# A change to a kernel

A Trainium2 kernel in Tile. Each change is traced through the code before it is run; then its result is given, and at the end why.

## The inputs

From the reference program:

~~~python
D_MODEL = 1024
BATCH = 1
SEQ = 256
DEPTH = 2
N_MIXERS = 2
N_EVEN = (DEPTH + 1) // 2
N_ODD = DEPTH // 2
ALPHA = (2.0 * DEPTH) ** 0.25
BETA_INIT = (8.0 * DEPTH) ** -0.25
LN_EPS = 1e-5
GDN_K_HEADS = 4
GDN_V_HEADS = 8
GDN_HEAD_K = 128
GDN_HEAD_V = 128
GDN_KDIM = GDN_K_HEADS * GDN_HEAD_K
GDN_VDIM = GDN_V_HEADS * GDN_HEAD_V
GDN_CONV = 4
GDN_CHUNK = 64
GDN_QKV = 2 * GDN_KDIM + GDN_VDIM
GDN_IN = GDN_QKV + GDN_VDIM + 2 * GDN_V_HEADS
GDN_EPS = 1e-6
SWA_Q_HEADS = 16
SWA_KV_HEADS = 2
SWA_GROUP = SWA_Q_HEADS // SWA_KV_HEADS
SWA_HEAD_DIM = 64
SWA_WINDOW = 128
SWA_BLOCK = 128
SWA_QDIM = SWA_Q_HEADS * SWA_HEAD_DIM
SWA_KVDIM = SWA_KV_HEADS * SWA_HEAD_DIM
SWA_IN = SWA_QDIM + 2 * SWA_KVDIM
REL_BUCKETS = 32
REL_MAX_DIST = 128
FFN_DIM = 2816
N_EXPERTS = 8
TOP_K = 2
EXPERT_DIM = 3584
N_HEADS = 8
HEAD_DIM = 128
ATTN_WIDTH = N_HEADS * HEAD_DIM
IDX_HEADS = 16
IDX_DIM = 64
TOPK_MAX = 256
Q_BLOCK = 128
D_RNN = 1408
RNN_BLOCKS = 16
CONV_WIDTH = 4
LRU_C = 8.0
def setup_inputs(seed=0):
    out = dict(first_inputs(seed))
    for name, value in second_inputs(seed + 1).items():
        if name != "x":
            out[name + "_2"] = value
    return out
def setup_inputs(seed=0):
    import zlib
    import numpy as np
    out = dict(_drawn_inputs(seed))
    spreads = {}
    factors = {'a_norm_w': 4.74,
     'b_b_in': 3.161,
     'b_sinks': 3.87,
     'norm_g_2': 3.681,
     'conv_b_2': 3.017,
     'b_rg_2': 8.0,
     'b_ig_2': 8.0,
     'final_g_2': 2.776}
    for name, (base, spread) in spreads.items():
        noise = np.random.default_rng([zlib.crc32(name.encode()), seed]).standard_normal(out[name].shape)
        drawn = base * np.exp(spread * noise) if base else spread * noise
        out[name] = __import__('jax').numpy.asarray(drawn.astype(out[name].dtype))
    for name, factor in factors.items():
        out[name] = (out[name] * factor).astype(out[name].dtype)
    return out
~~~

## The kernel

This version passes the check below. Parts that the changes do not touch are left out, as marked.

~~~python
import math
from contextlib import ExitStack
from itertools import chain, islice
import numpy as np
import concourse.bass as bass
import concourse.bacc as bacc
import concourse.tile as tile
from concourse import mybir
from concourse.masks import make_identity
from concourse.bass_utils import run_bass_kernel_spmd
F32 = mybir.dt.float32
F32R = mybir.dt.float32r
# ... lines 13 to 17 left out
P = 128
T = 256
D = 1024
KB = D // P
ALPHA = 4.0 ** 0.25
NEG = -1.0e30
RAWN = 2048
def dram(ap, offset, dims):
    return bass.AP(tensor=ap.tensor, offset=ap.offset + offset, ap=dims)
# ... lines 27 to 33 stand in the diff
    def __init__(self, ctx, tc, I):
        self.ctx, self.tc, self.nc, self.I = ctx, tc, tc.nc, I
        nc = self.nc
        pool = lambda name, **k: ctx.enter_context(tc.tile_pool(name=name, **k))
        self.const = pool("const", bufs=1)
        self.keep = pool("keep", bufs=1)
        self.small = pool("small", bufs=4)
        self.dpool = pool("dscr", bufs=1, space=bass.MemoryType.DRAM)
# ... lines 42 to 48 stand in the diff
        c = self.const
        self.ident = c.tile([P, P], F32, name="ident")
        make_identity(nc, self.ident)
        self.identR = c.tile([P, P], F32R, name="identR")
        nc.vector.tensor_copy(self.identR, self.ident)
        self.identH = c.tile([P, P], F16, name="identH")
        nc.vector.tensor_copy(self.identH, self.ident)
        self.mhalf = c.tile([P, 1], F32, name="mhalf")
# ... lines 57 to 59 left out
    def open_stream(self, raw, hil, spl=1024):
        cx = ExitStack()
        self.RAW, self.HIL, self.SPLN = raw, hil, spl
        self.stream = cx.enter_context(self.tc.tile_pool(name="stream", bufs=1, side="right", reuse_waits="tile"))
        return cx
# ... lines 65 to 68 left out
        return self.stream.tile([P, RAWN], F32, name="raw", bufs=self.RAW)
    def open_more(self, n):
        self.more, self.loads = n, -1
        self.morep = self.morecx.enter_context(self.tc.tile_pool(name="more", bufs=1, side="right", reuse_waits="tile"))
# ... lines 73 to 75 left out
    def load(self, src, nk, n):
        v = self.raw()[:, : nk * n].rearrange("p (k n) -> p k n", k=nk)
        self.nc.sync.dma_start(v, src.rearrange("(k p) n -> p k n", p=P))
        return v
    def split(self, raw, nk, n, p=P):
        nc = self.nc
        hi = self.stream.tile([P, self.SPLN], F32R, name="whi", bufs=self.HIL)
# ... lines 83 to 85 left out
        self.behind(nc.scalar.copy(hv, raw), self.fence_act)
        i = nc.vector.tensor_tensor(lv, raw, hv.bitcast(F32), op=ALU.subtract)
        self.behind(i, self.fence)
        return hv, lv
    def behind(self, i, other):
        if other is not None:
# ... lines 92 to 102 left out
    def lead(it, n):
        got = []
        for x in it:
            got.append(x)
            if len(got) > n:
                yield got.pop(0)
        yield from got
    def ahead(self, W, c0, n, m, kb=KB):
        key = (W.tensor.name, W.offset, c0)
        got, it = self.pre.setdefault(key, ([], None))
        if it is None:
            it = self.pieces(self.rows(W, c0, n), kb, n)
            self.pre[key] = (got, it)
        got += [next(it) for _ in range(m)]
    def wpieces(self, W, c0, n, kb):
        got, it = self.pre.pop((W.tensor.name, W.offset, c0), ((), None))
        return chain(got, it or self.pieces(self.rows(W, c0, n), kb, n))
    def pieces(self, src, kb, n):
        rk, sk = min(8, RAWN // n), min(8, self.SPLN // n)
        for k0 in range(0, kb, rk):
            nk = min(rk, kb - k0)
            raw = self.load(src(k0, nk), nk, n)
            for j in range(0, nk, sk):
                m = min(sk, nk - j)
                h, l = self.split(raw[:, j:j + m], m, n)
                yield k0 + j, m, h, l
    def rows(self, W, c0, n):
        return lambda k0, nk: W[k0 * P:(k0 + nk) * P, c0:c0 + n]
    def mm3(self, out, lh, ll, rh, rl, start, stop):
        mm = self.nc.tensor.matmul
        mm(out, lh, rh, start=start, stop=False, skip_group_check=True)
        mm(out, lh, rl, start=False, stop=False, skip_group_check=True)
        mm(out, ll, rh, start=False, stop=stop, skip_group_check=True)
    def psw(self):
        return self.pw.tile([P, 512], F32, name="w")
    def psa(self):
        return self.pa.tile([P, 512], F32, name="a")
    def later(self, gen):
        self.queue.append(gen)
# ... lines 142 to 151 left out
        while self.queue and (gen is None or gen in self.queue):
# ... lines 153 to 156 left out
    def all(*gens):
        for gen in gens:
            for _ in gen:
                pass
    @staticmethod
    def weave(a, b, first=0):
        yield from islice(b, first)
        for _ in a:
# ... lines 165 to 168 left out
    def side_step(self):
        self.owed += 1
        if self.side and self.owed >= self.SIDE:
            self.owed = 0
            if next(self.side, "end") == "end":
                self.side = None
    def finish_side(self):
        if self.side:
            for _ in self.side:
                pass
            self.side = None
    def proj_ct(self, *a, **k):
        for _ in self.ct(*a, **k):
            pass
    def proj_tok(self, *a, **k):
        for _ in self.tok(*a, **k):
            pass
    def ct(self, W, c0, ncols, x, evac, kb=KB):
        xh, xl = x
        nb = (ncols + P - 1) // P
        banks = [self.psw() for _ in range((nb + 1) // 2)]
        for k0, nk, h, l in self.wpieces(W, c0, ncols, kb):
            for b in range(nb):
                m = min(P, ncols - b * P)
                o = banks[b // 2][:m, (b % 2) * T:(b % 2) * T + T]
                for k in range(nk):
                    s = slice(b * P, b * P + m)
                    self.mm3(o, h[:, k, s], l[:, k, s], xh[:, k0 + k], xl[:, k0 + k],
                             start=(k0 + k == 0 and b % 2 == 0), stop=(k0 + k == kb - 1))
                yield
        for i, bank in enumerate(banks):
            n = min(2, nb - 2 * i)
            evac(2 * i, n, bank[:, : n * T].rearrange("p (b t) -> p b t", b=n))
    def tok(self, W, c0, ncols, x, evac, kb=KB):
        xh, xl = x
        banks = [self.psw(), self.psw()]
        for k0, nk, h, l in self.wpieces(W, c0, ncols, kb):
            for tb in range(2):
                s = slice(tb * P, tb * P + P)
                for k in range(nk):
                    self.mm3(banks[tb][:, :ncols], xh[:, k0 + k, s], xl[:, k0 + k, s], h[:, k], l[:, k],
                             start=(k0 + k == 0), stop=(k0 + k == kb - 1))
                    yield
        for tb in range(2):
            evac(tb, banks[tb][:, :ncols])
    def tok_first(self, W, c0, ncols, x, evac):
        xh, xl = x
        banks = [self.psw(), self.psw()]
        got = list(self.wpieces(W, c0, ncols, KB))
        for i in range(0, len(got), 2):
            for tb in range(2):
                s = slice(tb * P, tb * P + P)
                for k0, nk, h, l in got[i:i + 2]:
                    for k in range(nk):
                        self.mm3(banks[tb][:, :ncols], xh[:, k0 + k, s], xl[:, k0 + k, s], h[:, k], l[:, k],
                                 start=(k0 + k == 0), stop=(k0 + k == KB - 1))
        for tb in range(2):
            evac(tb, banks[tb][:, :ncols])
    def proj_out(self, W, kb, x, ps=None):
        xh, xl = x
        ps = ps or self.psa
        acc = [[ps() for _ in range(2)] for _ in range(2)]
        def run(piece, tb, cols=(0, 1)):
            k0, nk, h, l = piece
            s = slice(tb * P, tb * P + P)
            for k in range(nk):
                for c in cols:
                    cs = slice(c * 512, c * 512 + 512)
                    self.mm3(acc[tb][c], xh[:, k0 + k, s], xl[:, k0 + k, s], h[:, k, cs], l[:, k, cs],
                             start=(k0 + k == 0), stop=(k0 + k == kb - 1))
        tail = []
        for piece in self.pieces(self.rows(W, 0, D), kb, D):
            run(piece, 0)
            if piece[0] >= kb - (self.HIL - 1) * (self.SPLN // D):
                tail.append(piece)
# ... lines 244 to 251 left out
        return acc
    def to_xT(self, src, xT, tb):
        for half in range(2):
            i = self.to_xT_half(src[:, half * 512:half * 512 + 512], xT, tb, half)
        return i
    def to_xT_half(self, src, xT, tb, half):
        nc = self.nc
        xh, xl = xT
        s = slice(tb * P, tb * P + P)
        p = self.psa()
        for j in range(4):
            nc.tensor.transpose(p[:, j * P:(j + 1) * P], src[:, j * P:(j + 1) * P], self.ident)
        pv = p.rearrange("p (k t) -> p k t", k=4)
        hs = xh[:, half * 4:half * 4 + 4, s]
        self.last_act = nc.scalar.copy(hs, pv)
        return nc.vector.tensor_tensor(xl[:, half * 4:half * 4 + 4, s], pv, hs.bitcast(F32), op=ALU.subtract)
# ... lines 268 to 274 stand in the diff
        return t
    def ln_pool(self):
        self.lncx = ExitStack()
        self.lnp = self.lncx.enter_context(self.tc.tile_pool(name="lnp", bufs=1))
    def ln_params(self, i, j):
        self.gb = [self.bcast_row(self.I[n][i, j], D, n, self.lnp) for n in ("ln_g", "ln_b")]
    def layer_norm(self, acc, xt, want_T=True):
        nc = self.nc
        G, Bb = self.gb
        in_place = acc is None
        xn = xt if in_place else self.new_x()
        xT = self.new_xT() if want_T else None
        half = [slice(c * 512, c * 512 + 512) for c in range(2)]
        for tb in range(2):
            r = xn[:, tb]
            st = self.small.tile([P, 2, 6], F32, name="lnst")
            for c, cs in enumerate(half):
                if not in_place:
                    nc.vector.scalar_tensor_tensor(r[:, cs], xt[:, tb, cs], ALPHA, acc[tb][c], op0=ALU.mult, op1=ALU.add)
                nc.vector.bn_stats(st[:, c], r[:, cs])
            ag = self.small.tile([P, 2], F32, name="lnag")
# ... lines 296 to 299 left out
            for c, cs in enumerate(half):
                nc.vector.scalar_tensor_tensor(r[:, cs], r[:, cs], ag[:, 0:1], G[:, cs], op0=ALU.subtract, op1=ALU.mult)
            for c, cs in enumerate(half):
                last = nc.vector.scalar_tensor_tensor(r[:, cs], r[:, cs], ve[:, 1:2], Bb[:, cs], op0=ALU.mult, op1=ALU.add)
        if want_T:
            for tb in range(2):
                for c, cs in enumerate(half):
                    self.fence = self.to_xT_half(xn[:, tb, cs], xT, tb, c)
                    self.behind(self.fence, last)
        if not in_place:
            self.lncx.close()
        return xn, xT
    def gdn(self, xT):
        nc, I, tc = self.nc, self.I, self.tc
        v = nc.vector
        W = I["a_w_in"][0]
        xh, xl = xT
        N = T + P
        mm = lambda o, a, b, st=True, sp=True: nc.tensor.matmul(o, a, b, start=st, stop=sp, skip_group_check=True)
        flat = lambda t: t.rearrange("p a b -> p (a b)")
        four = lambda t: t.rearrange("p (a b) -> p a b", a=4)
        with ExitStack() as cx:
            g = cx.enter_context(self.tc.tile_pool(name="gdn", bufs=1))
            sm = cx.enter_context(self.tc.tile_pool(name="gdns", bufs=2))
# ... lines 324 to 328 left out
            nc.scalar.dma_start(par[:64], dram(I["a_conv_w"], 0, [[P, 64], [1, P]]))
            pp = self.psa()
            nc.tensor.transpose(pp[:, :64], par[:64], self.ident[:64, :64])
            cw = g.tile([P, 4, 16], F32, name="cw")
            v.tensor_copy(flat(cw), pp[:, :64])
            al = self.bcast_row(I["a_a_log"], 8, "al", g)
            dtb = self.bcast_row(I["a_dt_bias"], 8, "dtb", g)
            nw = self.bcast_row(I["a_norm_w"], P, "nw", g)
# ... lines 337 to 354 left out
            cols = {"k0": 512, "v0": 1024, "v1": 1536, "z0": 2048, "z1": 2560, "q0": 0}
            pieces = self.lead(chain(*(self.pieces(self.rows(W, cols[o], 512), KB, 512) for o in ("k0",) + self.ORD)), self.LEAD)
# ... lines 357 to 361 left out
            def post_step():
                if post and next(post[0], "end") == "end":
                    post.pop(0)
            def ct(after):
                banks = [self.psw(), self.psw()]
                for k0, nk, h, l in islice(pieces, KB // 2):
                    for b in range(4):
                        for k in range(nk):
                            c = slice(b * P, b * P + P)
                            self.mm3(banks[b // 2][:, (b % 2) * T:(b % 2) * T + T], h[:, k, c], l[:, k, c],
                                     xh[:, k0 + k], xl[:, k0 + k], start=(k0 + k == 0 and b % 2 == 0), stop=(k0 + k == KB - 1))
                        yield
                drain()
                post.append(after(banks))
            def tok(after):
                banks = [self.psw(), self.psw()]
                for k0, nk, h, l in islice(pieces, KB // 2):
                    for tb in range(2):
                        s = slice(tb * P, tb * P + P)
                        for k in range(nk):
                            self.mm3(banks[tb], xh[:, k0 + k, s], xl[:, k0 + k, s], h[:, k], l[:, k],
                                     start=(k0 + k == 0), stop=(k0 + k == KB - 1))
# ... lines 384 to 441 left out
            G, nG, GA, GP = (g.tile([P, 2, 8], F32, name=n) for n in ("G", "nG", "GA", "GP"))
# ... lines 443 to 570 left out
            take = ct(lambda banks: banks)
# ... lines 572 to 590 left out
            gb = g.tile([P, 2, 16], F32, name="gb")
# ... lines 592 to 602 left out
            for lg in range(7):
# ... lines 604 to 608 left out
                sel = nc.gpsimd.affine_select
# ... lines 610 to 614 left out
            owed, rate = 0.0, self.S0
# ... lines 616 to 625 left out
            def newton(gi):
# ... lines 627 to 637 left out
                for it in range(2):
# ... lines 639 to 641 left out
                    E = sm.tile([P, 4, P], F16, name="E", tag="As", bufs=6)
# ... lines 643 to 699 left out
            def run(*gens):
                gens = list(gens)
                owed = 0.0
# ... lines 703 to 736 left out
    def prepare(self):
        nc, I, v = self.nc, self.I, self.nc.vector
# ... lines 739 to 741 left out
        with ExitStack() as cx:
# ... lines 743 to 763 left out
            self.before = c.tile([P, 8, 8], F32, name="before")
            nc.gpsimd.affine_select(self.before, one[:, :64].rearrange("p (a b) -> p a b", a=8), pattern=[[1, 8], [-1, 8]],
                                    compare_op=ALU.is_gt, fill=0.0, base=0, channel_multiplier=0)
            self.slots = c.tile([P, P], F32, name="slots")
            nc.gpsimd.iota(self.slots, pattern=[[1, P]], base=0, channel_multiplier=0, allow_small_or_imprecise_dtypes=True)
            self.b2_par = []
            for l in range(2):
# ... lines 771 to 775 left out
                pc = c.tile([P, 55], F32, name=f"pc{l}")
# ... lines 777 to 795 left out
        nc, I = self.nc, self.I
# ... lines 797 to 829 left out
    def swa(self, xT, scratch):
        nc, I = self.nc, self.I
        W = I["b_w_in"][0]
        N = 384
        with ExitStack() as cx:
            g = cx.enter_context(self.tc.tile_pool(name="swa", bufs=1))
            sm = cx.enter_context(self.tc.tile_pool(name="swas", bufs=3))
# ... lines 837 to 840 left out
            def evkv(b0, n, p):
# ... lines 842 to 847 left out
                pv = self.psa()
# ... lines 849 to 862 left out
            for nb in range(2):
                w = P if nb == 0 else T
                j0 = P if nb == 0 else 0
                for a in range(0, 16, 4):
# ... lines 867 to 873 left out
                    sc = sm.tile([P, 4, w], F32, name="sc")
# ... lines 875 to 892 left out
                    for jb in range(w // P):
                        pt = self.psa()
# ... lines 895 to 901 left out
                    pv = po[0:64].rearrange("p (a b t) -> p a b t", a=2, b=2)
                    for i in range(2):
                        hi = oT[0][64 * i:64 * i + 64, a // 2:a // 2 + 2, nb * P:nb * P + P]
                        lo = oT[1][64 * i:64 * i + 64, a // 2:a // 2 + 2, nb * P:nb * P + P]
                        nc.scalar.copy(hi, pv[:, :, i])
                        nc.vector.tensor_tensor(lo, pv[:, :, i], hi.bitcast(F32), op=ALU.subtract)
        self.ln_pool()
        self.ln_params(1, 0)
        return self.proj_out(I["b_w_out"][0], KB, oT)
    def route(self, xT):
# ... lines 912 to 914 left out
        mm = lambda o, a, b, st, sp: nc.tensor.matmul(o, a, b, start=st, stop=sp, skip_group_check=True)
        pl = self.psa()
        for k in range(KB):
            self.mm3(pl[:8, :T], self.rt[0][:, k], self.rt[1][:, k], xT[0][:, k], xT[1][:, k], start=(k == 0), stop=(k == KB - 1))
        lt = g.tile([8, T], F32, name="lt")
        v.tensor_copy(lt, pl[:8, :T])
        pt = self.psa()
        for tb in range(2):
            nc.tensor.transpose(pt[:, tb * 8:tb * 8 + 8], lt[:, tb * P:tb * P + P], self.ident[:8, :8])
        lg = g.tile([P, 2, 8], F32, name="lg")
        v.tensor_copy(lg.rearrange("p a b -> p (a b)"), pt[:, :16])
# ... lines 926 to 929 left out
        v.tensor_tensor(eq, a, b, op=ALU.is_equal)
# ... lines 931 to 937 left out
        sel = g.tile([P, 2, 8], F32, name="sel")
        v.tensor_scalar(sel, rank, 2.0, None, op0=ALU.is_lt)
# ... lines 940 to 944 left out
        pos = g.tile([P, 2, 8], F32, name="pos")
        v.tensor_copy(pos.rearrange("p a b -> p (a b)"), pp[:, 0:16])
        mxc = g.tile([P, 1], F32, name="mxc")
        v.tensor_reduce(mxc, pp[:, 16:24], axis=AX.X, op=ALU.max)
        return lg, rank, sel, pos, mxc
    def gates(self, lg, rank, sel, mxc):
# ... lines 951 to 953 left out
        most = g.tile([P, 1], I32, name="most")
        v.tensor_copy(most, mxc)
        first = g.tile([P, 2, 8], F32, name="first")
        v.tensor_scalar(first, rank, 1.0, None, op0=ALU.is_lt)
# ... lines 958 to 960 left out
        v.tensor_tensor(w, sel, first, op=ALU.subtract)
        v.tensor_tensor(w, w, lg, op=ALU.mult)
        v.tensor_reduce(top[:, :, 1], w, axis=AX.X, op=ALU.add)
        v.tensor_tensor(top[:, :, 1], top[:, :, 1], top[:, :, 0], op=ALU.subtract)
# ... lines 965 to 968 left out
        gates = g.tile([P, 2, 8], F32, name="gates")
        for tb in range(2):
            v.tensor_scalar(w[:, tb], sel[:, tb], top[:, tb, 1:2], None, op0=ALU.mult)
            v.tensor_tensor(top[:, tb, 0:1], top[:, tb, 0:1], top[:, tb, 1:2], op=ALU.subtract)
            v.scalar_tensor_tensor(gates[:, tb], first[:, tb], top[:, tb, 0:1], w[:, tb], op0=ALU.mult, op1=ALU.add)
        return gates, most
    def moe(self, xt, xT):
        nc, I = self.nc, self.I
        E, F = 8, 3584
        cx = ExitStack()
        if not self.more:
            self.open_more(self.MORE)
        self.moep = g = cx.enter_context(self.tc.tile_pool(name="moe", bufs=1))
        wg, wu, wd = I["moe_w_gate"][0], I["moe_w_up"][0], I["moe_w_down"][0]
        bank = [self.psw(), self.psw()]
        def dense():
            for k0, nk, h, l in self.wpieces(wg[0], 0, 512, KB):
                for tb in range(2):
                    for k in range(nk):
                        s = slice(tb * P, tb * P + P)
                        self.mm3(bank[tb], xT[0][:, k0 + k, s], xT[1][:, k0 + k, s], h[:, k], l[:, k],
                                 start=(k0 + k == 0), stop=(k0 + k == KB - 1))
                    yield
        first = dense()
        for _ in range(self.GA):
            next(first)
        lg, rank, sel, pos, mxc = self.route(xT)
        self.all(first)
# ... lines 997 to 1022 stand in the diff
                if beside and next(beside[0], "end") == "end":
                    beside.pop(0)
            def down(c, hh, hl):
                for k0, nk, h, l in wsrc(wd, (c * 512, c * 512 + 512), (0, D)):
                    for k in range(k0, k0 + nk):
                        for o in range(2):
                            cs = slice(o * 512, o * 512 + 512)
                            self.mm3(bank[o], hh[:, k], hl[:, k], h[:, k - k0, cs], l[:, k - k0, cs],
                                     start=(c == 0 and k == 0), stop=(c == nc_ - 1 and k == 3))
                        aside()
            prev = None
            for c in range(nc_):
                banks = []
                for W in (wg, wu):
# ... lines 1037 to 1048 stand in the diff
                    banks.append(b)
# ... lines 1050 to 1055 stand in the diff
                for j in range(4):
                    nc.tensor.transpose(p[:, j * P:j * P + P], s[:, j * P:j * P + P], self.ident)
                hh = g.tile([P, 4, P], F32R, name="hTh", tag="hTh", bufs=3)
                hl = g.tile([P, 4, P], F32R, name="hTl", tag="hTl", bufs=3)
                pv = p.rearrange("p (a b) -> p a b", a=4)
                nc.scalar.copy(hh, pv)
                nc.vector.tensor_tensor(hl, pv, hh.bitcast(F32), op=ALU.subtract)
                prev = (c, hh, hl)
            down(*prev)
# ... lines 1065 to 1071 stand in the diff
                for c in range(2):
                    yh, yl = (g.tile([P, 512], F32R, name=n, tag=n, bufs=3) for n in ("hTh", "hTl"))
                    nc.scalar.copy(yh, bank[c])
                    nc.vector.tensor_tensor(yl, bank[c], yh.bitcast(F32), op=ALU.subtract)
                    ys.append((yh, yl))
                    yield
                for tb in range(2):
                    for c in range(2):
                        cs = slice(c * 512, c * 512 + 512)
                        z = self.psa()
                        nc.tensor.matmul(z, pmT[:, tb], ys[c][0], start=True, stop=False)
                        nc.tensor.matmul(z, pmT[:, tb], ys[c][1], start=False, stop=True)
                        nc.vector.scalar_tensor_tensor(acc[:, tb, cs], z, gate(tb), acc[:, tb, cs], op0=ALU.mult, op1=ALU.add)
                        yield
            return add()
        def source(e):
            def src(W, r, c):
# ... lines 1089 to 1113 stand in the diff
        with self.tc.If(n > P):
            tab = g.tile([P, E, 2, 3], F32, name="tab")
            for tb in range(2):
                nc.vector.tensor_scalar(tab[:, :, tb, 0], pos[:, tb], -float(P), None, op0=ALU.add)
                nc.vector.tensor_copy(tab[:, :, tb, 1], sel[:, tb])
# ... lines 1119 to 1133 stand in the diff
        self.C128, self.S128, self.C64, self.S64 = (c.tile([P, T], F32, name=n) for n in ("C128", "S128", "C64", "S64"))
        with ExitStack() as cx:
            t = cx.enter_context(self.tc.tile_pool(name="rope", bufs=1))
            row = t.tile([1, 2, P], F32, name="row")
            inv = np.power(np.float32(10000.0), -np.arange(0, 128, 2, dtype=np.float32) / np.float32(128))
            for i in range(64):
                nc.gpsimd.memset(row[0:1, 0, i:i + 1], float(inv[i]))
            nc.vector.tensor_copy(row[0:1, 0, 64:128], row[0:1, 0, 0:64])
# ... lines 1142 to 1146 left out
            for i in range(2):
                nc.tensor.matmul(p[:, i:i + 1], row[0:1, i], one, start=(i == 0), stop=True, skip_group_check=True)
# ... lines 1149 to 1151 left out
            nc.scalar.dma_start(pi, dram(I["positions_2"], 0, [[0, P], [1, T]]))
# ... lines 1153 to 1159 left out
            for i, (C, S) in enumerate(((self.C128, self.S128), (self.C64, self.S64))):
# ... lines 1161 to 1165 left out
                v.tensor_scalar(k, k, magic, None, op0=ALU.subtract)
# ... lines 1167 to 1170 left out
                for j in range(P // h):
                    r = slice(j * h, j * h + h)
# ... lines 1173 to 1178 left out
    def idx_ahead(self, l):
# ... lines 1180 to 1182 left out
        self.ahead(self.I["w_in_2"][l], 2 * D, 512, 2)
    def rope(self, dst, p, n, C, S, h, sm, rows=P):
# ... lines 1185 to 1187 left out
        nc.vector.tensor_tensor(dst, p, b(C, slice(0, rows)), op=ALU.mult)
        for j in range(rows // h):
            o = slice(j * h, j * h + h)
            i = slice((j ^ 1) * h, (j ^ 1) * h + h)
            nc.vector.tensor_tensor(t[o, :n], p[i], b(S, o), op=ALU.mult)
        nc.gpsimd.tensor_tensor(dst, dst, t[:rows, :n], op=ALU.add)
    def rms(self, x, acc, G, pool, last=False):
        nc, v = self.nc, self.nc.vector
        xT = None if last else self.new_xT()
        for tb in range(2):
            o = pool.tile([P, D], F32, name="rmo", bufs=2)
            ss = self.small.tile([P, 4], F32, name="rms")
            for c in range(2):
                cs = slice(c * 512, c * 512 + 512)
                if acc is not None:
                    v.tensor_tensor(x[:, tb, cs], x[:, tb, cs], acc[tb][c], op=ALU.add)
                nc.scalar.activation(o[:, cs], x[:, tb, cs], AF.Square, accum_out=ss[:, c:c + 1])
            v.tensor_tensor(ss[:, 2:3], ss[:, 0:1], ss[:, 1:2], op=ALU.add)
            v.tensor_scalar(ss[:, 2:3], ss[:, 2:3], 1.0 / D, 1e-6, op0=ALU.mult, op1=ALU.add)
            nc.gpsimd.tensor_tensor(ss[:, 3:4], ss[:, 2:3], self.mhalf, op=ALU.pow)
            for c in range(2):
                cs = slice(c * 512, c * 512 + 512)
                v.scalar_tensor_tensor(o[:, cs], x[:, tb, cs], ss[:, 3:4], G[:, cs], op0=ALU.mult, op1=ALU.mult)
                if last:
                    nc.sync.dma_start(self.out[0, tb * P:tb * P + P, cs], o[:, cs])
# ... lines 1213 to 1222 stand in the diff
            o = o2[:, tb]
            s6 = self.small.tile([P, 2, 6], F32, name="lnst")
            for c, cs in enumerate(half):
                v.bn_stats(s6[:, c], x[:, tb, cs])
            a = self.small.tile([P, 2], F32, name="lnag")
            v.bn_aggr(a, s6)
            e = self.small.tile([P, 2], F32, name="lnve")
            v.tensor_scalar(e[:, 0:1], a[:, 1:2], 1e-5, None, op0=ALU.add)
            nc.gpsimd.tensor_tensor(e[:, 1:2], e[:, 0:1], self.mhalf, op=ALU.pow)
            q = self.small.tile([P, 4], F32, name="rms")
            for cs in half:
                v.scalar_tensor_tensor(x[:, tb, cs], x[:, tb, cs], a[:, 0:1], G[:, cs], op0=ALU.subtract, op1=ALU.mult)
            for c, cs in enumerate(half):
                v.scalar_tensor_tensor(x[:, tb, cs], x[:, tb, cs], e[:, 1:2], B[:, cs], op0=ALU.mult, op1=ALU.add)
                nc.scalar.activation(o[:, cs], x[:, tb, cs], AF.Square, accum_out=q[:, c:c + 1])
            v.tensor_tensor(q[:, 2:3], q[:, 0:1], q[:, 1:2], op=ALU.add)
            v.tensor_scalar(q[:, 2:3], q[:, 2:3], 1.0 / D, 1e-6, op0=ALU.mult, op1=ALU.add)
            nc.gpsimd.tensor_tensor(q[:, 3:4], q[:, 2:3], self.mhalf, op=ALU.pow)
            for c, cs in enumerate(half):
                v.scalar_tensor_tensor(o[:, cs], x[:, tb, cs], q[:, 3:4], G2[:, cs], op0=ALU.mult, op1=ALU.mult)
                self.fence = self.to_xT_half(o[:, cs], xT, tb, c)
        return xT
# ... lines 1245 to 1249 left out
    def layer2(self, l, x, xT, g_next):
        nc, I, v = self.nc, self.I, self.nc.vector
        W = I["w_in_2"][l]
        NB = 11
        mm = lambda o, a, b, st=True, sp=True: nc.tensor.matmul(o, a, b, start=st, stop=sp, skip_group_check=True)
        cx = ExitStack()
        g = cx.enter_context(self.tc.tile_pool(name=f"b2{l}", bufs=1))
        sm = cx.enter_context(self.tc.tile_pool(name=f"b2s{l}", bufs=2))
        self.b2_consts(g)
        xh, xl = xT
        vv = self.new_x()
        def evv(half):
            return lambda tb, p: nc.scalar.copy(vv[:, tb, half * 512:half * 512 + 512], p)
        self.tok_first(W, 2 * D, 512, xT, evv(0))
        h, lo = self.idx_w
        bk = self.psw()
        for k in range(KB):
            self.mm3(bk[:80, :T], h[:, k], lo[:, k], xh[:, k], xl[:, k], start=(k == 0), stop=(k == KB - 1))
        iwT = sm.tile([P, T], F32, name="iwT", tag="t2", bufs=3)
        nc.scalar.mul(iwT[64:80], bk[64:80, :T], 1.0 / 32)
        ik = g.tile([P, 1, T], F32, name="ik")
        self.rope(ik[0:64], bk[0:64, :T].rearrange("p (b t) -> p b t", b=1), 1, self.C64, self.S64, 32, sm, 64)
        nc.scalar.copy(ik[64:128], ik[0:64])
        iw = g.tile([P, 2, 16], F32, name="iw")
        bw = self.psa()
        for tb in range(2):
            nc.tensor.transpose(bw[:, tb * 16:tb * 16 + 16], iwT[64:80, tb * P:tb * P + P], self.ident[64:80, 64:80])
# ... lines 1277 to 1282 left out
        pc, pb, sp2, sp4 = self.b2_par[l]
        xc = g.tile([P, NB, T], F32, name="xc", tag="X11")
        scr = [self.dpool.tile([NB * P, T], F32, name=f"scr{l}{i}") for i in range(3)]
        by128 = lambda t: t.rearrange("(b p) t -> p b t", p=P)
        by88 = lambda t: t.rearrange("(n p) t -> p n t", p=88)
        def evxr(b0, n, p, base=0):
            for j in range(n):
                b = base + b0 + j
                t = xc[:, b]
                nc.scalar.activation(t, p[:, j], AF.Identity, scale=pc[:, 33 + b:34 + b], bias=pc[:, 44 + b:45 + b])
                for s in range(1, 4):
                    q = (3 - s) * 11 + b
                    v.scalar_tensor_tensor(t[:, s:], p[:, j, :T - s], pc[:, q:q + 1], t[:, s:], op0=ALU.mult, op1=ALU.add)
            bs = slice(base + b0, base + b0 + n)
            nc.sync.dma_start(by128(scr[0])[:, bs], xc[:, bs])
        def gates(half, th, tl):
            ns = slice(8 * half, 8 * half + 8)
# ... lines 1300 to 1302 left out
            for n in ("w_rg_2", "w_ig_2"):
                raw = self.raw()[:88, :8 * 88].rearrange("p (k n) -> p k n", k=8)
                nc.sync.dma_start(raw, I[n][l, ns].rearrange("n i o -> i n o"))
                ws.append(self.split(raw, 8, 88, 88))
            yield
            for j in range(0, 8, 4):
                js = slice(j, j + 4)
                nc.scalar.copy(xh88[:88, js], xl88[:88, js])
                lo88 = xl88[:88, js].bitcast(F32R)
                nc.gpsimd.tensor_tensor(lo88, xl88[:88, js], xh88[:88, js].bitcast(F32), op=ALU.subtract)
            for i, (wh, wl) in enumerate(ws):
                for j in range(0, 8, 2):
                    bank = self.psw()
                    for b in range(2):
                        self.mm3(bank[:88, b * T:b * T + T], wh[:, j + b], wl[:, j + b], xh88[:88, j + b],
# ... lines 1318 to 1367 left out
        def project_qkv():
            for name, tag, c0 in (("qT", "Q11", 0), ("kT", "K11", D)):
                dst = qkv[name] = g.tile([P, 8, T], F32, name=name, tag=tag)
# ... lines 1371 to 1378 left out
        for tb in range(2):
            w = P if tb == 0 else T
            sc = g.tile([P, w], F32, name=f"sc{tb}")
# ... lines 1382 to 1440 left out
        for tb in range(2):
            w = P if tb == 0 else T
            nj = w // P
            q0 = slice(tb * P, tb * P + P)
            for a in range(0, 8, 4):
                po = self.psa()
                for a2 in (a, a + 2):
# ... lines 1448 to 1451 left out
                    sc = sm.tile([P, 2, w], F32, name="at", tag="sc", bufs=3)
                    v.scalar_tensor_tensor(sc, ps[:, :2 * w].rearrange("p (a k) -> p a k", a=2), 128.0 ** -0.5,
                                           selb[tb][:, None, :].to_broadcast([P, 2, w]), op0=ALU.mult, op1=ALU.add)
                    mx = sm.tile([P, 2], F32, name="amx")
                    v.tensor_reduce(mx, sc, axis=AX.X, op=ALU.max)
                    v.tensor_scalar(mx, mx, -1.0, None, op0=ALU.mult)
                    su = sm.tile([P, 2], F32, name="asu")
                    for i in range(2):
                        nc.scalar.activation(sc[:, i], sc[:, i], AF.Exp, bias=mx[:, i:i + 1], accum_out=su[:, i:i + 1])
                    v.reciprocal(su, su)
                    for i in range(2):
                        v.tensor_scalar(sc[:, i], sc[:, i], su[:, i:i + 1], None, op0=ALU.mult)
                    self.step(4)
                    pt = self.psa()
                    for i in range(2):
                        for jb in range(nj):
                            nc.tensor.transpose(pt[:, (i * nj + jb) * P:(i * nj + jb + 1) * P], sc[:, i, jb * P:jb * P + P], self.ident)
                    pT = sm.tile([P, 2, nj, P], F32, name="apT")
                    nc.scalar.copy(pT.rearrange("p a b c -> p (a b c)"), pt[:, :2 * w])
# ... lines 1471 to 1481 left out
        for a in range(0, 8, 2):
            nc.scalar.copy(yah[:, a:a + 2], ga[:, a:a + 2])
            nc.gpsimd.tensor_tensor(yal[:, a:a + 2], ga[:, a:a + 2], yah[:, a:a + 2].bitcast(F32), op=ALU.subtract)
        self.finish()
        mgT = self.new_xT()
        for half in range(2):
            def evya(b0, n, p, half=half):
                bs = slice(half * 4 + b0, half * 4 + b0 + n)
# ... lines 1490 to 1493 left out
                v.scalar_tensor_tensor(mgT[1][:, bs], y, 0.5, mgT[0][:, bs].bitcast(F32), op0=ALU.mult, op1=ALU.subtract)
            self.proj_ct(I["w_out_attn_2"][l], 512 * half, 512, (yah, yal), evya)
        cx.close()
        with ExitStack() as cx:
            lp = cx.enter_context(self.tc.tile_pool(name=f"rms{l}", bufs=1))
            G = self.bcast_row(g_next, D, "rg", lp)
            acc = self.proj_out(I["w_o_2"][l], KB, mgT)
            if l == 0:
                self.idx_ahead(1)
            return self.rms(x, acc, G, lp, last=(l == 1))
    def ffn(self, xT):
        nc, I = self.nc, self.I
# ... lines 1506 to 1508 left out
        cx = ExitStack()
        self.ln_pool()
        f = cx.enter_context(self.tc.tile_pool(name="ffn", bufs=1))
# ... lines 1512 to 1514 left out
        while c0 < Fd:
# ... lines 1516 to 1523 left out
            def evu(b0, nb, p, c0=c0):
# ... lines 1525 to 1527 left out
                nc.scalar.copy(hh[:, b:b + nb], s[:, :nb])
                nc.vector.tensor_tensor(hl[:, b:b + nb], s[:, :nb], hh[:, b:b + nb].bitcast(F32), op=ALU.subtract)
            self.proj_ct(wg, c0, n, xT, evg)
            self.proj_ct(wu, c0, n, xT, evu)
            c0 += n
        self.ln_params(0, 1)
        acc = self.proj_out(wd, nf, (hh, hl))
        cx.close()
        return acc, relrow
def body(ctx, tc, I, out, upto=99, only2=False, start=1):
    nc = tc.nc
    net = Net(ctx, tc, I)
    xt = net.new_x()
    for tb in range(2):
        nc.sync.dma_start(xt[:, tb], I["x"][0, tb * P:tb * P + P])
    def done(x):
        nc.sync.dma_start(out.rearrange("b (t p) d -> p (b t) d", p=P), x)
    if only2:
        net.tables = ctx.enter_context(tc.tile_pool(name="tables", bufs=1, side="right"))
        net.prepare()
        st = net.open_stream(3, 6)
        net.idx_ahead(0)
    else:
        st = net.open_stream(3, 6)
        xT = net.new_xT()
        for tb in range(2):
            net.fence = net.to_xT(xt[:, tb], xT, tb)
        net.fence_act = net.last_act
        if start == 1:
            acc = net.gdn(xT)
        st.close()
        net.tables = ctx.enter_context(tc.tile_pool(name="tables", bufs=1, side="right"))
        st = net.open_stream(7, 3, 2048)
        if start == 1:
            net.ahead(I["ffn_w_gate"][0], 0, 512, 1)
            xt, xT = net.layer_norm(acc, xt)
        if upto > 1 and start <= 2:
            acc, relrow = net.ffn(xT)
            net.ahead(I["b_w_in"][0], 1024, 256, 1)
            xt, xT = net.layer_norm(acc, xt)
        if start > 2:
            relrow = net.prepare()
        if upto > 2 and start <= 3:
            acc = net.swa(xT, relrow)
            net.open_more(net.MORE)
            net.ahead(I["moe_w_gate"][0, 0], 0, 512, 1)
# ... lines 1574 to 1589 stand in the diff
            st = net.open_stream(3, 6)
        if upto < 5:
            done(xt)
            return st.close()
    net.out = out
    if only2:
      with tc.tile_pool(name="rms_in", bufs=1) as lp:
        xT = net.rms(xt, None, net.bcast_row(I["norm_g_2"][0], D, "rg", lp), lp)
    net.layer2(1, xt, net.layer2(0, xt, xT, I["norm_g_2"][1]), I["final_g_2"])
    st.close()
_INS = ["x", "a_w_in", "a_conv_w", "a_a_log", "a_dt_bias", "a_norm_w", "a_w_out", "b_w_in", "b_b_in", "b_sinks",
        "b_w_out", "rel_bias", "ffn_w_gate", "ffn_w_up", "ffn_w_down", "moe_router", "moe_w_gate", "moe_w_up",
        "moe_w_down", "ln_g", "ln_b", "positions_2", "norm_g_2", "w_in_2", "conv_w_2", "conv_b_2", "w_rg_2", "b_rg_2",
        "w_ig_2", "b_ig_2", "lru_lambda_2", "w_out_attn_2", "w_out_rnn_2", "w_o_2", "final_g_2"]
def kernel(**inputs):
    nc = bacc.Bacc("TRN2", target_bir_lowering=False, num_devices=1)
    arrays, I = {}, {}
    for name in _INS:
        a = np.ascontiguousarray(inputs[name])
        arrays[f"in_{name}"] = a
        I[name] = nc.dram_tensor(f"in_{name}", a.shape, mybir.dt.from_np(a.dtype), kind="ExternalInput").ap()
    out = nc.dram_tensor("out_x", (1, T, D), F32, kind="ExternalOutput").ap()
# ... lines 1612 to 1615 left out
~~~

## The check

Each version is built for the chip and then run in the instruction-level simulator with its race detector on. The run must end, and the outputs must be finite and agree with the reference within bounds. A version can fail by a data race, a semaphore race, a deadlock, NaN or inf, wrong values, a read of memory that it has not written, or a refusal by the build. The simulator fills memory that was never written with NaN and refuses most reads of bytes that still belong to an earlier tile. Tile gives a tile its slot at its first write; tiles of one tag take their slots in the order in which the code first writes them, while other ready work may be reordered; a deadlock over slots is found when the kernel is built. The race detector takes semaphore waits and drains, with what follows from them, as order. Queue order serves between TensorE's matmuls and transposes, except in the row-tile case below; on another engine it does not order a compute instruction's write after an earlier compute instruction's read, whatever the distance. It also counts as data races, when nothing orders them, two engines on one PSUM bank and 32-partition quadrant, reads included; two matmuls from different row tiles of one tiling mode into one bank and quadrant; and two Pool instructions in which different Q7 cores both read or both write the same 16 partitions, the cores being counted from each operand's start partition. A wait on an engine's compute instruction covers its earlier compute instructions. Most reads of SBUF or PSUM bytes last written under another tensor's name are refused, padding included.

## Change 1, to the kernel above

~~~diff
--- before.py
+++ after.py
@@ -27,7 +27,7 @@
 class Net:
     FB = 4
     SIDE = 12
-    MORE = 5
+    MORE = 4
     GA = 2
     ORDERED = (mybir.EngineType.PE,)
     S0, S1, S2, DV, DEP, LEAD, SL, SL2, ORD = 1.5, 0.75, 0.75, 0, 2, 2, 7, 2, ('v0', 'v1', 'q0', 'z0', 'z1')
@@ -42,7 +42,7 @@
         self.pw = pool("pw", bufs=4, space=bass.MemoryType.PSUM)
         self.pa = pool("pa", bufs=4, space=bass.MemoryType.PSUM)
         self.queue = []
-        self.side, self.owed = None, 0
+        self.side, self.owed, self.flip = None, 0, 0
         self.pre = {}
         self.more, self.loads, self.morecx = 0, 0, ExitStack()
         self.fence = self.fence_act = None
@@ -268,7 +268,8 @@
     def new_xT(self):
         return (self.keep.tile([P, KB, T], F32R, name="xTh"), self.keep.tile([P, KB, T], F32R, name="xTl"))
     def new_x(self):
-        return self.keep.tile([P, 2, D], F32, name="xt", bufs=2)
+        self.flip = 1 - self.flip
+        return self.keep.tile([P, 2, D], F32, name=f"xt{self.flip}")
     def bcast_row(self, src_ap, n, name, pool=None, bufs=None):
         t = (pool or self.keep).tile([P, n], F32, name=name, **({"bufs": bufs} if bufs else {}))
         self.nc.sync.dma_start(t, dram(src_ap, 0, [[0, P], [1, n]]))
@@ -997,26 +998,43 @@
         gd = [g.tile([P, 512], F32, name="gd", tag=n, bufs=3) for n in ("hTh", "hTl")]
         for tb in range(2):
             (nc.scalar.copy if tb else nc.vector.tensor_copy)(gd[tb], bank[tb])
-        gT = [self.keep.tile([P, 2, KB, P], F32R, name=n, tag=t) for n, t in (("gh", "xTh"), ("gl", "xTl"))]
-        def gather(e, col, out):
-            pm = g.tile([P, 2, P], F32, name="pm", bufs=3)
-            for tb in range(2):
-                pc, sc = col(tb)
-                i = nc.vector.tensor_scalar(pm[:, tb], self.slots, pc, sc, op0=ALU.is_equal, op1=ALU.mult)
-            gh, gl = (t[:, e % 2] for t in gT)
-            out[:] = pm, gh, gl
-            yield i
+        gh = self.keep.tile([P, KB, 2, P], F32R, name="gh", tag="xTh")
+        gl = g.tile([P, KB, 2, P], F32R, name="gl")
+        xtok = []
+        def select(cols):
+            pm = g.tile([P, 2, 2, P], F32R, name="pm", bufs=2)
+            for e, col in enumerate(cols):
+                for tb in range(2):
+                    pc, sc = col(tb)
+                    i = nc.vector.tensor_scalar(pm[:, tb, e], self.slots, pc, sc, op0=ALU.is_equal, op1=ALU.mult)
+            return pm, i
+        def gather_one(pm, e, x):
             for k0 in range(0, KB, 4):
                 p = self.psa()
                 for k in range(4):
                     for tb in range(2):
-                        nc.tensor.matmul(p[:, k * P:k * P + P], xt[:, tb, (k0 + k) * P:(k0 + k + 1) * P], pm[:, tb],
+                        nc.tensor.matmul(p[:, k * P:k * P + P], x[:, tb, (k0 + k) * P:(k0 + k + 1) * P], pm[:, tb, e].bitcast(F32),
                                          start=(k == 0 and tb == 0), stop=(tb == 1), skip_group_check=True)
-                pv = p.rearrange("p (k s) -> p k s", k=4)
-                nc.scalar.copy(gh[:, k0:k0 + 4], pv)
-                nc.vector.tensor_tensor(gl[:, k0:k0 + 4], pv, gh[:, k0:k0 + 4].bitcast(F32), op=ALU.subtract)
+                pv, ks = p.rearrange("p (k s) -> p k s", k=4), slice(k0, k0 + 4)
+                nc.scalar.copy(gh[:, ks, e], pv)
+                nc.vector.tensor_tensor(gl[:, ks, e], pv, gh[:, ks, e].bitcast(F32), op=ALU.subtract)
                 yield
-        def expert(wsrc, pm, gh, gl, gate, beside, first=None):
+        def gather_two(pm):
+            for k0 in range(0, KB, 2):
+                for src, dst in zip(xtok, (gh, gl)):
+                    p = self.psa()
+                    for k in range(2):
+                        for tb in range(2):
+                            nc.tensor.matmul(p[:, k * T:k * T + T], src[:, tb, (k0 + k) * P:(k0 + k + 1) * P],
+                                             pm[:, tb].rearrange("p a b -> p (a b)"),
+                                             start=(k == 0 and tb == 0), stop=(tb == 1), skip_group_check=True)
+                    dv, pv = dst[:, k0:k0 + 2].rearrange("p k e s -> p k (e s)"), p.rearrange("p (k s) -> p k s", k=2)
+                    if dst is gh:
+                        nc.scalar.copy(dv, pv)
+                    else:
+                        nc.vector.tensor_copy(dv, pv)
+                    yield
+        def expert(wsrc, pm, e, gate, beside, then, first=None):
             bank = [self.psa(), self.psa()]
             nc_ = F // 512
             def aside():
@@ -1037,12 +1055,12 @@
                     b = self.psw()
                     if c == 0 and W is wg and first:
                         for tb in range(2):
-                            nc.tensor.matmul(b, pm[:, tb], first[tb], start=(tb == 0), stop=(tb == 1), skip_group_check=True)
+                            nc.tensor.matmul(b, pm[:, tb, e].bitcast(F32), first[tb], start=(tb == 0), stop=(tb == 1), skip_group_check=True)
                         banks.append(b)
                         continue
                     for k0, nk, h, l in wsrc(W, (0, D), (c * 512, 512)):
                         for k in range(nk):
-                            self.mm3(b, gh[:, k0 + k], gl[:, k0 + k], h[:, k], l[:, k],
+                            self.mm3(b, gh[:, k0 + k, e], gl[:, k0 + k, e], h[:, k], l[:, k],
                                      start=(k0 + k == 0), stop=(k0 + k == KB - 1))
                         aside()
                         aside()
@@ -1050,6 +1068,8 @@
                 s = g.tile([P, 512], F32, name="s")
                 nc.scalar.activation(s, banks[0], AF.Silu)
                 nc.vector.tensor_tensor(s, s, banks[1], op=ALU.mult)
+                if c == nc_ - 1:
+                    then()
                 if prev:
                     down(*prev)
                 p = self.psa()
@@ -1065,7 +1085,7 @@
             def add():
                 pt = self.psa()
                 for tb in range(2):
-                    nc.tensor.transpose(pt[:, tb * P:tb * P + P], pm[:, tb], self.ident)
+                    nc.tensor.transpose(pt[:, tb * P:tb * P + P], pm[:, tb, e].bitcast(F32), self.ident)
                 pmT = g.tile([P, 2, P], F32R, name="pmT", bufs=2)
                 nc.scalar.copy(pmT.rearrange("p a b -> p (a b)"), pt[:, :T])
                 ys = []
@@ -1089,25 +1109,47 @@
                 W, kb = W[e, r[0]:r[1]], (r[1] - r[0]) // P
                 return self.wpieces(W, c[0], c[1], kb)
             return src
-        got = [[] for _ in range(E)]
-        take = [gather(e, lambda tb, e=e: (pos[:, tb, e:e + 1], sel[:, tb, e:e + 1]), got[e]) for e in range(E)]
-        self.fence = next(take[0])
-        self.all(take[0])
+        cols = [lambda tb, e=e: (pos[:, tb, e:e + 1], sel[:, tb, e:e + 1]) for e in range(E)]
+        pm, self.fence = select(cols[:2])
+        self.all(gather_one(pm, 0, xt))
+        xscr = self.dpool.tile([T, D], F32, name="xscr")
+        nc.scalar.dma_start(xscr.rearrange("(t p) d -> p t d", p=P), xt)
         gates, most = self.gates(lg, rank, sel, mxc)
-        acc = self.new_x()
-        for tb in range(2):
-            nc.scalar.mul(acc[:, tb], xt[:, tb], ALPHA)
-        beside = []
+        def tokens():
+            xtok[:] = [self.new_x().bitcast(F32R), self.keep.tile([P, 2, D], F32R, name="xtokl", tag="xTl")]
+            for tb in range(2):
+                nc.scalar.copy(xtok[0][:, tb], xt[:, tb])
+                yield
+                nc.vector.tensor_tensor(xtok[1][:, tb], xt[:, tb], xtok[0][:, tb].bitcast(F32), op=ALU.subtract)
+                yield
+                nc.scalar.mul(xt[:, tb], xt[:, tb], ALPHA)
+                yield
+        def load_gb():
+            self.flip = 1 - self.flip
+            gb.append(self.new_x())
+            for i in range(2):
+                nc.sync.dma_start(gb[0][:, i], dram(I["ln_b" if i else "ln_g"][1, 1], 0, [[0, P], [1, D]]))
+            yield
+        acc, gb = xt, []
+        beside = [gather_one(pm, 1, xt), tokens()]
+        nxt = []
         for e in range(E):
-            beside += take[e + 1:e + 2]
-            add = expert(source(e), *got[e], lambda tb, e=e: gates[:, tb, e:e + 1], beside, gd if e == 0 else None)
+            def then():
+                if e % 2 == 1 and e < E - 1:
+                    nxt[:] = [select(cols[e + 1:e + 3])[0]]
+                    beside.append(gather_two(nxt[0]))
+                    if e == E - 3:
+                        beside.append(load_gb())
+            add = expert(source(e), pm, e % 2, lambda tb, e=e: gates[:, tb, e:e + 1], beside, then, gd if e == 0 else None)
             self.all(*beside)
             beside[:] = [add]
+            if e % 2 == 1 and nxt:
+                pm = nxt.pop()
         self.all(add)
         self.fence = None
-        self.overflow(gather, expert, pos, sel, gates, most)
-        return acc, cx
-    def overflow(self, gather, expert, pos, sel, gates, most):
+        self.overflow(xscr, select, gather_one, expert, pos, sel, gates, most)
+        return acc, gb[0], cx
+    def overflow(self, xscr, select, gather, expert, pos, sel, gates, most):
         nc, I, g = self.nc, self.I, self.moep
         E = 8
         n = nc.values_load(most[0:1, 0:1], min_val=0, max_val=T)
@@ -1119,15 +1161,17 @@
                 nc.vector.tensor_copy(tab[:, :, tb, 2], gates[:, tb])
             scr = self.dpool.tile([E, P, 6], F32, name="moetab")
             nc.sync.dma_start(scr.rearrange("e p c -> p e c"), tab.rearrange("p e a b -> p e (a b)"))
+            x = self.keep.tile([P, 2, D], F32, name="xo", tag="xTl")
+            nc.sync.dma_start(x, xscr.rearrange("(t p) d -> p t d", p=P))
             with self.tc.For_i(0, E, 1) as i:
                 cur = g.tile([P, 2, 3], F32, name="cols")
                 nc.sync.dma_start(cur.rearrange("p a b -> p (a b)"), scr[bass.ds(i, 1)].rearrange("o p c -> p (o c)"))
-                got = []
-                self.all(gather(0, lambda tb: (cur[:, tb, 0:1], cur[:, tb, 1:2]), got))
+                pm, _ = select([lambda tb: (cur[:, tb, 0:1], cur[:, tb, 1:2])])
+                self.all(gather(pm, 0, x))
                 def dyn(W, r, c):
                     return self.pieces(lambda k0, nk: W[bass.ds(i, 1), r[0] + k0 * P:r[0] + (k0 + nk) * P, c[0]:c[0] + c[1]]
                                        .rearrange("o k n -> (o k) n"), (r[1] - r[0]) // P, c[1])
-                self.all(expert(dyn, *got, lambda tb: cur[:, tb, 2:3], []))
+                self.all(expert(dyn, pm, 0, lambda tb: cur[:, tb, 2:3], [], lambda: None))
     def rope_tables(self):
         nc, I = self.nc, self.I
         c = self.tables
@@ -1213,10 +1257,10 @@
                 else:
                     self.to_xT_half(o[:, cs], xT, tb, c)
         return xT
-    def norm_in(self, x, GB, pool):
+    def norm_in(self, x, gb, G2, pool):
         nc, v = self.nc, self.nc.vector
         xT = self.new_xT()
-        G, B, G2 = GB
+        G, B = gb[:, 0], gb[:, 1]
         half = [slice(c * 512, c * 512 + 512) for c in range(2)]
         o2 = pool.tile([P, 2, D], F32, name="o2")
         for tb in range(2):
@@ -1574,16 +1618,15 @@
             xt, xT = net.layer_norm(acc, xt)
             net.ahead(I["moe_w_gate"][0, 0], 0, 512, 1)
         if upto > 3:
-            acc, cx = net.moe(xt, xT)
+            acc, gb, cx = net.moe(xt, xT)
             net.close_more()
             lp = cx.enter_context(tc.tile_pool(name="lnp", bufs=1))
             st.close()
             st = net.open_stream(3, 6)
             if upto > 4:
                 net.idx_ahead(0)
-            GB = [net.bcast_row(I[n][1, 1], D, n, lp) for n in ("ln_g", "ln_b")]
-            GB.append(net.bcast_row(I["norm_g_2"][0], D, "rg", lp))
-            xt, xT = acc, net.norm_in(acc, GB, lp)
+            G2 = net.bcast_row(I["norm_g_2"][0], D, "rg", lp)
+            xt, xT = acc, net.norm_in(acc, gb, G2, lp)
             cx.close()
         else:
             st.close()
~~~

### Trace

1. The hunks, in order.
- `MORE` goes from 5 to 4: fewer raw slots in pool `more`.
- `self.flip` is added, starting at 0.
- `new_x` drops tag `xt` with `bufs=2`. It toggles `flip` and returns tag `xt0` or `xt1`, each one slot in `keep` (bufs=1), 8 KiB per partition.
- MoE gather: `gh` keeps tag `xTh`, `gl` moves to pool `moe`, and `pm` becomes F32R `[P,2,2,P]` with two slots. `select`, `gather_one` and `gather_two` replace `gather`.
- `expert` gains `e` and `then`; `add` indexes `pm[:, tb, e]`.
- Driver: `xscr` in DRAM, `tokens()`, `load_gb()`, `acc = xt`, expert pairs.
- `overflow` reloads x from `xscr` under tag `xTl`.
- `norm_in` takes `gb` and `G2`; `body` follows.

2. `pm` slots. `select(cols[:2])` writes pair 0. `then` at e=1 in the last chunk (c=6) writes pair 1 in slot 2, while pair 0 is still needed by `add` of experts 0 and 1. At e=3 pair 2 needs pair 0's slot. Its last reader is the transpose in `add` of expert 1, which runs as `beside` of expert 2. Slots suffice.

3. `gh` and `gl` hold one pair. Is expert 1's operand overwritten early? `then()` stands after `banks` of c=6 are complete for both `wg` and `wu`, and the remaining `down` calls read `hh`, `hl`. So `gather_two` is written after the last reader in program order, and Tile's tracking orders the writes behind the reads. For e=0, `gather_one(pm, 1, xt)` fills index 1 of the same tiles; expert 0 reads index 0. Closed.

4. Closures. `then` reads `e` in its own iteration. `add` reads the parameters `pm` and `e` of its own `expert` call, so `pm = nxt.pop()` does not affect a pending generator. Pairs run (0,1), (2,3), (4,5), (6,7); at e=7 the test `e < E - 1` is false and `nxt` is empty. Indices hold.

5. `acc = xt` in place. Does scaling by ALPHA reach a gather that needs raw x? `beside = [gather_one(pm, 1, xt), tokens()]` runs the gather first, and `tokens` copies the high half and forms the low half before `nc.scalar.mul(xt[:, tb], xt[:, tb], ALPHA)`. The DMA to `xscr` is traced earlier still. `add` of expert 0 first runs in expert 1, after `tokens` has finished. Values stay right.

6. Operand legality. `gather_two` multiplies F32R by F32R; `gather_one` and `first` use F32 through `.bitcast(F32)` on both sides. A bank holds 2×256 fp32 = 2 KiB, one bank. `start` is only on the first matmul of the bank. The Trainium skill's PSUM page says that this clears the bits of the whole bank and that later groups in disjoint columns then overwrite, so the k=1 columns are right.

7. The tag sequence of `new_x`, with `flip` = 0 at first:
- `body` x: flip 1, `xt1`.
- `layer_norm` after gdn: `xt0`.
- `layer_norm` after ffn: `xt1`.
- `layer_norm` after swa: `xt0`.
- `tokens`: flip 1, `xt1` for `xtok[0]`.
- `load_gb`: flip set to 0, then `new_x` sets it to 1, so `xt1` again.

Is `load_gb` stuck behind `xtok[0]`? It is appended after the last `gather_two` (at e=5, for experts 6 and 7), and `aside` exhausts `beside[0]` before moving on. The last reader precedes it, so that slot frees. `acc` is in `xt0`.

8. Now `layer2`. `body` calls `net.layer2(1, xt, net.layer2(0, xt, xT, ...))` with `xt = acc`, in `xt0`. Each call runs `vv = self.new_x()`. For l=0, flip goes 1 → 0 and `vv` is tagged `xt0`, whose only slot holds x. Is x finished by then? No: `return self.rms(x, acc, G, lp, ...)` ends the layer with `v.tensor_tensor(x[:, tb, cs], x[:, tb, cs], acc[tb][c], op=ALU.add)`, and layer 1 does so again on the same x.

9. Does the slot free by some other route? The first write of `vv` is the `nc.scalar.copy(vv[...], p)` of `evv(0)` and needs the release of x. That release waits for every accessor of x, including `rms` of both layers. `rms` adds `proj_out(I["w_o_2"][l], KB, mgT)`, traced after all of layer 0's projections, and its weights and PSUM slots queue behind the bank that `evv` must evacuate. `vv` can be written only after `rms`, and x stays in use past the second layer: a cycle.

10. Could an unseen `new_x` call shift the parity? Some lines of gdn, ffn and swa are left out. Suppose the parity were the other one: `vv` of l=0 would take `xt1` and `vv` of l=1 would take `xt0`. x is never moved between the calls, so of any two consecutive `new_x` calls while x lives one names x's tag. Extra calls inside `layer2` cannot avoid that, and `flip` is new, so unchanged left-out lines cannot adjust it. The old tag `xt` with two slots let both `vv` tiles use the one slot x did not hold.

11. Remaining places. `xo` under `xTl` follows `xtokl`, whose last reader was the last `gather_two`. `gb` is filled by two DMAs before `norm_in` reads `gb[:, 0]` and `gb[:, 1]`. The `xscr` write is tracked before its read-back. Space: `MORE` falls and the x buffers still total two; the full total cannot be formed from the printed lines.

12. Weighing. The MoE rewrite closes in every place tried. The alternating tag with one slot collides with the live residual in one of the two `layer2` calls whatever the parity, by the printed count in the first. The wait can never be satisfied, and slot deadlocks are found at build time. The forecast is a deadlock over the slot of `xt0`.

Verdict before the run: it deadlocks (chance of passing: 4 in 100).

### Result

The version deadlocked.

~~~text
DeadlockException: Deadlock detected!
Tile xt0_13499 (needed by I-13560, InstTensorCopy from kernel.py::1306) is waiting for a slot of tag 'xt0' (without tag= or offset=, a tile's tag is its name) of pool 'keep' (bufs=1); all of that tag's slots are held by xt0_4973.
Tile w_15479 (needed by I-15487, InstMatmult from kernel.py::133) is waiting for a slot of tag 'w' (without tag= or offset=, a tile's tag is its name) of pool 'pw' (bufs=4); all of that tag's slots are held by w_13500, w_13501, w_15400, w_15401.
Tile whi_15702 (needed by I-15704, InstTensorCopy from kernel.py::86) is waiting for a slot of tag 'whi' (without tag= or offset=, a tile's tag is its name) of pool 'stream' (bufs=6); all of that tag's slots are held by whi_15483, whi_15522, whi_15558, whi_15591, whi_15636, whi_15670.
Tile raw_15982 (needed by I-15983, InstDMACopy from kernel.py::78) is waiting for a slot of tag 'raw' (without tag= or offset=, a tile's tag is its name) of pool 'stream' (bufs=3); all of that tag's slots are held by raw_15700, raw_15822, raw_15896.
If the tiles on a line above must be live at the same time, raise bufs= for their tag or give some of them another tag.
  line 1655, in kernel: with tile.TileContext(nc) as tc, ExitStack() as ctx:
~~~

## Trying a fix

Step 8 of the trace found this: xt0_13499, first written by the copy at line 1306, is layer 0's vv, and xt0_4973 is the live residual x, which holds tag xt0's only slot. The w, whi and raw lines queue behind it. Both vv tiles need the other tag.

~~~diff
--- before.py
+++ after.py
@@ -1128,4 +1128,5 @@
             self.flip = 1 - self.flip
             gb.append(self.new_x())
+            self.flip = 1 - self.flip
             for i in range(2):
                 nc.sync.dma_start(gb[0][:, i], dram(I["ln_b" if i else "ln_g"][1, 1], 0, [[0, P], [1, D]]))
@@ -1303,4 +1304,5 @@
         xh, xl = xT
         vv = self.new_x()
+        self.flip = 1 - self.flip
         def evv(half):
             return lambda tb, p: nc.scalar.copy(vv[:, tb, half * 512:half * 512 + 512], p)
~~~

After load_gb flip is 0, the residual's tag. Each layer2 call then takes xt1 for vv and restores flip, so both calls avoid xt0; only2 works likewise with the tags exchanged. Layer 0's vv waits for gb, whose last readers are in norm_in, and layer 1's waits for layer 0's. No space is added. Left are a left-out new_x call in layer2, and a race or wrong value in the mixture rewrite that the deadlock hid. Chance of passing: 85 in 100.

The patched version passed the check.

The run bears out that steering both `vv` tiles to the free tag ends the deadlock, and no fault showed behind it; the patched version was not run on a chip. The patch cures the fault for the check and gives up no part of the change. The `only2` path, which the forecast says works likewise, was not shown by this run. Any later `new_x` call must still keep `flip` on the residual's tag by hand.

## Why change 1 failed

The rule that decides: a tile can take a slot only after the tile that holds it is released, and that release waits for every use. A one-slot tag therefore cannot serve a new tile while an older one is live, when the older one's remaining uses depend on the new tile. The `bufs=1` in the message gives that count. In the first kernel the two slots of tag `xt` let `vv` take whichever one x did not hold.

On a chip. The build stops while the instructions are being ordered, so no program exists and nothing reaches a chip.

The trace in hindsight. The forecast was right, by the true cause: step 7's tag count and step 8's `vv`.

Details in four steps are false.
- Step 9, "its weights and PSUM slots queue behind the bank": `proj_out` defaults to `ps or self.psa`, pool `pa`, while the stuck banks are `w`. Its weight part fits the message. In the same step x is not in use "past the second layer", only up to that layer's `rms`.
- Step 10, "of any two consecutive `new_x` calls while x lives one names x's tag": `tokens` and `load_gb` both take `xt1`. The two `layer2` calls do differ.
- Step 6, "through `.bitcast(F32)` on both sides": only `pm` is bitcast; `xt` and `gd` are F32 tiles.
- Step 2, "still needed by `add` of experts 0 and 1": expert 0's `add` has six yields and the `aside` calls exhaust it in expert 1's first chunk, so at c=6 only expert 1's `add` still needs pair 0. The conclusion that two slots suffice stands.

The message settles step 10's doubt over left-out lines: the blocked tile is of tag `xt0`. The patched version's pass agrees with the conclusions of steps 2 to 6 on the mixture rewrite.

To carry over. When one tag with two slots is replaced by alternating one-slot tags, write out the tag of every call in order, through the last layer, and check that none names the tag of an older tile whose remaining uses depend on the new one, as those of a residual that is updated in place across layers do.
